# A change to a kernel

A Trainium2 kernel in raw Bass. Each change is traced through the code before it is run; then its result is given, and at the end why.

## The inputs

From the reference program:

~~~python
D_MODEL = 1024
BATCH = 1
SEQ = 512
DEPTH = 1
RWKV_HEADS = 8
RWKV_HEAD = 64
RWKV_W = RWKV_HEADS * RWKV_HEAD
DIFF_HEADS = 4
DIFF_QK = 64
DIFF_V = 2 * DIFF_QK
DIFF_W = DIFF_HEADS * DIFF_V
MIX_W = RWKV_W + DIFF_W
DECAY_LORA = 64
ICLR_LORA = 64
GATE_LORA = 160
RWKV_COLS = [RWKV_W, RWKV_W, RWKV_W, DECAY_LORA, ICLR_LORA, GATE_LORA]
SHIFT_COLS = sum(RWKV_COLS)
DIFF_COLS = [DIFF_HEADS * 2 * DIFF_QK, DIFF_HEADS * 2 * DIFF_QK, DIFF_W]
PROJ_W = SHIFT_COLS + sum(DIFF_COLS)
D_FF = 2816
FFN_RES = 0.5
Q_BLOCK = 128
NORM_EPS = 1e-6
GN_EPS = 64e-5
SUBLN_EPS = 1e-5
_first_inputs = first_inputs
_narrow_inputs = first_inputs
GRID_W = 64
CTX_LEN = 256
D_CONV = 1024
CONV_WIDTH = 31
N_HEADS = 8
QK_NOPE = 128
QK_ROPE = 64
V_DIM = 128
Q_LORA = 384
KV_LORA = 256
ROPE_THETA = 10000.0
ATTN_SCALE = (QK_NOPE + QK_ROPE) ** -0.5
D_FF_2 = ((8 * D_MODEL // 3 + 255) // 256) * 256
EPS = 1e-6
_OFF_Q = 2 * D_CONV
_OFF_KV = _OFF_Q + Q_LORA
_OFF_KR = _OFF_KV + KV_LORA
def setup_inputs(seed=0):
    out = dict(first_inputs(seed))
    for name, value in second_inputs(seed + 1).items():
        if name != "x":
            out[name + "_2"] = value
    for name, value in third_inputs(seed + 2).items():
        if name != "x":
            out[name + "_3"] = value
    return out
def setup_inputs(seed=0):
    import zlib
    import numpy as np
    out = dict(_drawn_inputs(seed))
    spreads = {}
    factors = {'g_q_2': 3.362,
     'g_kv_2': 3.874,
     'ln1_g_3': 2.697,
     'p_3': 5.81,
     'ln1_b_3': 6.504,
     'ple_gate_w_3': 8.0,
     'ple_proj_w_3': 5.798}
    for name, (base, spread) in spreads.items():
        noise = np.random.default_rng([zlib.crc32(name.encode()), seed]).standard_normal(out[name].shape)
        drawn = base * np.exp(spread * noise) if base else spread * noise
        out[name] = __import__('jax').numpy.asarray(drawn.astype(out[name].dtype))
    for name, factor in factors.items():
        out[name] = (out[name] * factor).astype(out[name].dtype)
    return out
~~~

## The kernel

This version passes the check below. Parts that the changes do not touch are left out, as marked.

~~~python
import itertools
from contextlib import ExitStack, contextmanager
import concourse.bass as bass
from concourse import mybir
F32 = mybir.dt.float32
F32R = mybir.dt.float32r
ALU = mybir.AluOpType
ACT = mybir.ActivationFunctionType
AX = mybir.AxisListType
P = 128
SEQ = 512
TT = SEQ // P
CTX = 256
KEYS = CTX + SEQ
# ... lines 15 to 55 left out
        self.first, self.rest = first, rest
# ... lines 57 to 67 left out
    first = SEM_SETS[_uses[0] % 2]
# ... lines 69 to 77 left out
def macro(nc, first=None, counted=True):
    first = first or MACRO_SETS[_uses[1] % 2]
# ... lines 80 to 83 left out
        def sem(name):
            s = ctx.enter_context(nc.semaphore(f"{name}_{used[0]}", first + used[0]))
            used[0] += 1
            assert first + used[0] <= (MACRO_SETS + SEM_SETS)[1 + (first >= 150)]
            return s
        m.sem = sem
# ... lines 90 to 106 left out
def keep_busy(k, pe, bank, n, cols=slice(0, SEQ)):
    moving = k.mats[:, 0:4, :].rearrange("p m n -> p (m n)")
    for _ in range(n):
        pe.matmul(k.ps[:, bank, cols], mat(k, "ones"), moving[:, cols], start=True, stop=True)
# ... lines 111 to 133 left out
    g0 = k.chunk
    k.chunk += n
    with stage(k.nc, "acc_free", *sems) as (block, acc_free, *more):
        S = Kit()
        S.acc_free = acc_free
        S.more = more
        @block.sync
        def _(sp):
            for c in range(g0, g0 + n):
                next_load(k, sp, c)
        @block.scalar
        def _(act):
            for i in range(n):
                next_hi(k, act, g0 + i)
                evac_act(act, i // unroll, i % unroll, S)
        @block.vector
        def _(dve):
            dve.sem_inc(acc_free, banks)
            for name, first in credits:
                dve.sem_inc(more[sems.index(name)], first)
            for i in range(n):
                next_lo(k, dve, g0 + i)
                evac_dve(dve, i // unroll, i % unroll, S)
        if pool is not None:
            @block.gpsimd
            def _(gp):
                pool(gp, S)
# ... lines 161 to 192 left out
        def at(eng, j, b, S):
            if b % per == per - 1:
                fl = b // per
                evac(eng, j * tiles + fl, j * (tiles // 2) + fl // 2, fl % banks, S)
# ... lines 197 to 202 left out
    def __init__(self, k, ctx, n, h, banks, evac_act, evac_dve, first=104):
        self.k, self.n, self.h, self.banks = k, n, h, banks
        self.evac_act, self.evac_dve = evac_act, evac_dve
        self.g0, self.at = k.chunk, 0
# ... lines 207 to 263 left out
        sq = ctx.enter_context(k.nc.sbuf_tensor(k.name("sq"), [P, 2, n], F32))
# ... lines 265 to 270 left out
        def _(pe):
            if center:
                for t in range(nt):
                    mm = pe.matmul(mean, mat(k, "ones"), src[:, t, :], start=t == 0, stop=t == nt - 1)
                mm.then_inc(mean_ready, 1)
            for t in range(nt):
                pe.wait_ge(sq_ready, t + 1)
                pe.matmul(total, mat(k, "ones"), sq[:, t % 2, :], start=t == 0,
                          stop=t == nt - 1).then_inc(sq_used, 1)
# ... lines 280 to 354 left out
        def _(dve):
            dve.scalar_tensor_tensor(dst[:, :, :], y[:, :, :], half, dst[:, :, :],
                                     ALU.mult, ALU.add).then_inc(added, 1)
# ... lines 358 to 360 left out
        def _(act):
            for t in range(nt):
                act.activation(dst[0][:, t0 + t, :], src[:, t, :], ACT.Copy).then_inc(hi_ready, 1)
        @block.vector
        def _(dve):
            for t in range(nt):
                dve.wait_ge(hi_ready, t + 1)
                dve.tensor_tensor(dst[1][:, t0 + t, :], src[:, t, :], dst[0][:, t0 + t, :].bitcast(F32),
                                  ALU.subtract).then_inc(lo_ready, 1)
# ... lines 370 to 383 left out
        self.k, self.x, self.gain, self.h, self.sq, self.tmp, self.rs = k, x, gain, h, sq, tmp, rs
# ... lines 385 to 397 left out
        act.activation(self.rs, self.tmp, ACT.Exp, scale=-0.5).then_inc(self.rs_ready, 1)
# ... lines 399 to 447 left out
        act.activation(self.rs, self.tmp, ACT.Exp, scale=-0.5).then_inc(self.rs_ready, 1)
# ... lines 449 to 474 left out
    def pe_lead(self, pe, g0, outs, between=None):
# ... lines 476 to 501 left out
    def __init__(self, k, m, x, sq, tmp, rs, bank, eps=1e-6):
        self.k, self.x, self.sq, self.tmp, self.rs, self.bank, self.eps = k, x, sq, tmp, rs, bank, eps
# ... lines 504 to 514 left out
        act.activation(self.rs, self.tmp, ACT.Exp, scale=-0.5).then_inc(self.rs_ready, 1)
# ... lines 516 to 540 left out
        self.g0 = k.chunk
# ... lines 542 to 598 left out
        self.k, self.tiles, self.rows, self.ring, self.free = k, tiles, rows, ring, free
# ... lines 600 to 637 left out
    def __init__(self, k, m, kt, src, gain, x, y, sq, acc, tmp, a, bank, lead=None, src_ready=None,
                 free=(), mod=None):
        self.k, self.kt, self.src, self.gain, self.x, self.y = k, kt, src, gain, x, y
        self.sq, self.acc, self.tmp, self.a, self.bank = sq, acc, tmp, a, bank
        self.lead, self.src_ready, self.free, self.mod = lead, src_ready, free, mod
        self.per = (kt + 7) // 8
        self.g0 = k.chunk
# ... lines 645 to 705 left out
        act.activation(self.a, self.tmp, ACT.Exp, scale=-0.5).then_inc(self.a_ready, 1)
# ... lines 707 to 901 left out
        self.g0 = k.chunk
# ... lines 903 to 953 left out
        jobs = [(src, dst, T) for src, dst in pairs for T in range(TT)]
        @block.tensor
        def _(pe):
            for n, (src, dst, T) in enumerate(jobs):
                if n >= 4:
                    pe.wait_ge(copied, n - 3)
                for c in range(4):
                    mm = pe.transpose(k.ps[:, n % 4, c * P:(c + 1) * P],
                                      src[:, c, T * P:(T + 1) * P], mat(k, "ident"))
                mm.then_inc(turned, 1)
            keep_busy(k, pe, 4, 1)
        @block.scalar
        def _(act):
            for n, (src, dst, T) in enumerate(jobs):
                act.wait_ge(turned, n + 1)
                act.activation(dst[:, T, :], k.ps[:, n % 4, :], ACT.Copy).then_inc(copied, 1)
# ... lines 970 to 973 left out
        def _(dve):
            dve.tensor_tensor(lam[:, 0:1], col(k, "lam", 0), col(k, "lam", 1), ALU.mult).then_inc(prod, 1)
            dve.tensor_tensor(lam[:, 1:2], col(k, "lam", 2), col(k, "lam", 3), ALU.mult).then_inc(prod, 1)
            dve.wait_ge(exped, 1)
            dve.tensor_tensor(lam[:, 4:5], lam[:, 3:4], lam[:, 2:3], ALU.subtract).then_inc(lam_ready, 1)
            dve.wait_ge(lam_ready, 1)
            dve.tensor_scalar(lam[:, 5:6], lam[:, 4:5], -LAMBDA_INIT, None, ALU.add).then_inc(lam_ready, 1)
            dve.tensor_scalar(lam[:, 6:7], col(k, "subln"), 1.0 - LAMBDA_INIT, None,
                              ALU.mult).then_inc(lam_ready, 1)
        @block.tensor
        def _(pe):
            pe.wait_ge(prod, 2)
            pe.matmul(k.ps[:, 4, 0:2], mat(k, "ones"), lam[:, 0:2], start=True, stop=True).then_inc(summed, 1)
            for T in range(TT):
                for c in range(4):
                    mm = pe.transpose(k.ps[:, T, c * P:(c + 1) * P], v[:, c, T * P:(T + 1) * P], mat(k, "ident"))
                mm.then_inc(turned, 1)
            keep_busy(k, pe, 5, 1)
        @block.scalar
        def _(act):
            act.wait_ge(summed, 1)
            act.activation(lam[:, 2:4], k.ps[:, 4, 0:2], ACT.Exp).then_inc(exped, 1)
            for T in range(TT):
                act.wait_ge(turned, T + 1)
                act.activation(vt[:, T, :], k.ps[:, T, :], ACT.Copy).then_inc(copied, 1)
class DiffAttention:
    JOBS = [(h, i) for h in range(4) for i in range(TT)]
    STEPS = 2 * len(JOBS) + 2
    def __init__(self, k, ctx, q, kk, vt, yd, s, pt, st, neg_lam):
        self.k, self.q, self.kk, self.vt, self.yd = k, q, kk, vt, yd
        self.s, self.pt, self.st, self.neg_lam = s, pt, st, neg_lam
        self.at = 0
# ... lines 1006 to 1020 left out
        k, jobs = self.k, self.JOBS
# ... lines 1022 to 1053 left out
        k, s, st = self.k, self.s, self.st
# ... lines 1055 to 1062 left out
                dve.tensor_tensor(k.ps[:, 4:6, w - P:w], k.ps[:, 4:6, w - P:w], bcast_mid(mat(k, "after"), 2), ALU.add)\
# ... lines 1064 to 1082 left out
        k, jobs, s, st = self.k, self.JOBS, self.s, self.st
# ... lines 1084 to 1120 left out
        def _(sp):
            sp.dma_start(lora[:, :], lora_d).then_inc(loaded, 16)
            bg.sp(sp, gaps)
# ... lines 1124 to 1241 left out
        self.k, self.at, self.xt, self.at_ready, self.parts = k, at, xt, at_ready, parts
# ... lines 1243 to 1320 left out
def rwkv_matrices_and_inverses(k, rw, a_t, b_t, v_tok, tri, arb, rv, y, xt, tmp, diff):
    r, key = rw[:, 3:7, :], rw[:, 7:11, :]
    am = rw[:, 0, :].rearrange("p (a n) -> p a n", a=2)
    jobs = [(c, q, T) for c in range(4) for q in range(2) for T in range(TT)]
# ... lines 1325 to 1328 left out
    with stage(k.nc, *names, *more) as (block, mats_ready, am_ready, at_ready, arb_ready, v_ready, kept, *sems):
# ... lines 1330 to 1349 left out
        def _(gp):
            for c in range(4):
                for l in range(inv.LEVELS):
                    inv.gp(gp, c, l)
        @block.tensor
        def _(pe):
            products(pe, 0)
            for n, (c, q, T) in enumerate(jobs):
# ... lines 1358 to 1362 left out
                hp, hc = slice(64 * q, 64 * q + 64), slice(c * P + 64 * q, c * P + 64 * q + 64)
# ... lines 1364 to 1404 left out
        def _(act):
            for n, (c, q, T) in enumerate(jobs):
                hp, hc = slice(64 * q, 64 * q + 64), slice(c * P + 64 * q, c * P + 64 * q + 64)
                if level(n):
                    inv.act(act, c - 1, level(n))
                act.wait_ge(v_ready, n + 1)
                act.activation(rv[:, T, hc], k.ps[:, 7, 0:64], ACT.Copy).then_inc(kept, 1)
                act.activation(y[hp, c, T * P:(T + 1) * P], k.ps[hp, 7, P:2 * P], ACT.Copy).then_inc(kept, 1)
                diff.act(act, gaps[n])
            for l in range(inv.LEVELS):
                if l:
                    inv.act(act, 3, l)
                diff.act(act, gaps[last + l])
def rwkv_scan_and_finish(k, rw, a_t, pc, v_tok, b_tok, k_tok, xt, arb, rv, y, yd, lam, g_up, g_up_d,
# ... lines 1419 to 1421 left out
    with macro(nc, first=104, counted=False) as m:
# ... lines 1423 to 1429 left out
        block = m.block
        AS, U = (0, 5), (1, 6)
        def rows(j):
# ... lines 1433 to 1435 left out
        def head(h):
# ... lines 1437 to 1452 left out
        def _(sp):
            sp.dma_start(g_up[:, :, :], g_up_d.rearrange("p (a n) -> p a n", a=2)).then_inc(loaded, 16)
            sp.wait_ge(loaded, 16)
        @block.gpsimd
        def _(gp):
            for c in range(4):
                gp.tensor_tensor(sq_d[:, c, :], yd[:, c, :], yd[:, c, :], ALU.mult).then_inc(squared, 1)
        @block.tensor
        def _(pe):
            for j in range(8):
# ... lines 1463 to 1481 left out
                if j < 7:
                    for h in range(8):
                        c, hp, hc = head(h)
                        pe.matmul(k.ps[hp, 2, c * 64:c * 64 + 64], k_tok[tp, T, hc], v_tok[tp, T, hc],
                                  start=h < 2, stop=False, skip_group_check=True)
                    for h in range(8):
                        c, hp, hc = head(h)
# ... lines 1489 to 1501 left out
                for h in range(8):
                    c, hp, hc = head(h)
# ... lines 1504 to 1627 left out
def mixer(k, rw, qkv, yd, bg, rs, lora_d, g_up_d):
# ... lines 1629 to 1631 left out
    v_tok, sig, b_t, a_t, sq = (four(n, kb) for n, kb in (
        ("v_tok", 30), ("sig", 94), ("b_t", 102), ("a_t", 110), ("sq", 118)))
# ... lines 1634 to 1638 left out
    vt, s, pt, rv, y, arb, xt = (four("vt", 62), four("scores", 70), four("probs_t", 78), four("rv", 86),
                                 four("y", 94), at(k, "arb", 118, [P, 8, TT, 64]), at(k, "xt", 126, [P, 8, TT, 64]))
    lam, st = at(k, "lam", 135, [P, 8]), at(k, "softmax_stats", 135.25, [P, 4, 8])
# ... lines 1642 to 1655 left out
def at(k, name, kb, shape, dtype=F32):
    return k.nc.alloc_sbuf_tensor_at(k.name(name), shape, dtype, offset=k.arena + int(kb * 1024))
def parts(k, name, kb, n):
    return at(k, name + "_hi", kb, [P, n, SEQ], F32R), at(k, name + "_lo", kb + 2 * n, [P, n, SEQ], F32R)
def block_rings(k, kb=120):
    sg, up, sq = (at(k, n, kb + o, [P, 2, SEQ]) for n, o in (("sg", 0), ("up", 4), ("sq", 8)))
    acc, a, rs = (at(k, n, kb + o, [P, SEQ]) for n, o in (("acc", 12), ("a", 14), ("rs", 16)))
    return sg, up, sq, acc[:, :], a[:, :], rs[:, :]
def first_feed_forward(k, x, vecs, mats, x_t, rw, hm):
    nc = k.nc
    gain = lambda name: (lambda t: col(k, name, t))
    sg, up, sq, acc, a, rs = block_rings(k, 126)
    first, rest_hi, rest_lo = parts(k, "mid", 62, 8), at(k, "mid_rest_hi", 0, [P, FFT - 8, SEQ], F32R), \
# ... lines 1669 to 1671 left out
    rows, ring = at(k, "c_rows", 94, [P, 2 * D]), at(k, "mod_ring", 102, [P, 2, CHUNK])
# ... lines 1673 to 1707 left out
        def _(gp):
            for i, e in enumerate((1e-6, 64e-5, 1e-5, 10.397207708399179)):
                gp.memset(k.epsb[:, i:i + 1], e).then_inc(eps_made, 1)
            down.pool_add(gp)
# ... lines 1712 to 1750 left out
        def _(pe):
            pe.wait_ge(ones_in, 16)
            glu.pe(pe)
            down.pe(pe)
            proj.pe(pe)
    return rs2
def second_feed_forward(k, x, rw, yd, modx, modc, gains):
    nc = k.nc
    gain = lambda name: (lambda t: col(k, name, t))
    sg, up, sq, acc, a, rs = block_rings(k)
    cat, h, mid = parts(k, "cat", 54, DT), parts(k, "h", 88, DT), parts(k, "mid", 0, FFT)
    y_mix, y = at(k, "y_mix", 30, [P, DT, SEQ]), at(k, "y", 104, [P, DT, SEQ])
    rows, ring = at(k, "c_rows", 88, [P, 2 * D]), at(k, "mod_ring", 96, [P, 2, CHUNK])
# ... lines 1764 to 1777 left out
        def _(sp):
            mixed.sp(sp)
            glu.sp(sp)
            down.sp(sp)
        @m.block.scalar
        def _(act):
            for t in range(DT):
                copies.act_tile(act, t)
            mixed.act(act)
            feed.act_ready(act, glu.g0)
            act.preload_act_table_set("silu_and_others")
            glu.act(act)
            act.wait_ge(gains_made, 1)
            down.act(act)
            for t in range(DT):
                act.wait_ge(down.x_ready, t + 1)
                factor.act_tile(act, t)
            factor.act_factor(act)
        @m.block.vector
        def _(dve):
            dve.tensor_scalar(k.half[:, DT:2 * DT], k.vecs[:, VEC["ffn2_post_g"]:VEC["ffn2_post_g"] + DT], 0.5, None,
                              ALU.mult).then_inc(gains_made, 1)
            for t in range(DT):
                copies.dve_tile(dve, t)
            mixed.dve(dve)
            mixed.dve_add(dve)
            glu.dve(dve)
            down.dve(dve)
            down.dve_add(dve)
            dve.wait_ge(mod.used, mod.sums(len(mod.tiles)))
            modulation(k, dve, gains_made, modx, modc, gains)
        @m.block.gpsimd
        def _(gp):
            mixed.pool_add(gp)
        @m.block.tensor
        def _(pe):
            mixed.pe(pe)
            glu.pe(pe)
            down.pe(pe)
            pe.wait_ge(mod.used, mod.sums(len(mod.tiles)))
            keep_busy(k, pe, 7, 3)
            for t in range(DT):
                factor.pe_square(pe, t)
            keep_busy(k, pe, 7, 3)
# ... lines 1822 to 1839 left out
CONV_ORDER = [t for t in range(TAPS) if t != HALO] + [HALO]
def conv_tap(k, dve, u, acc, tile, n, done, after):
    tap = CONV_ORDER[n]
# ... lines 1843 to 1850 left out
    else:
        out = row[:, HALO:HALO + SEQ] if n == TAPS - 1 else acc[:, :]
        dve.scalar_tensor_tensor(out, row[:, tap:tap + SEQ], w, acc[:, :], ALU.mult, ALU.add)\
           .then_inc(done, 1)
def modulation(k, dve, made, modx, modc, gains):
# ... lines 1856 to 1860 left out
    for i, (m, scale, g) in enumerate(((modx, 8, "g_mix"), (modc, 8, "g_mix"), (modx, 32, "g_ffn"))):
        dve.scalar_tensor_tensor(gains[:, i * DT:(i + 1) * DT], m[:, scale:scale + DT], 1.0,
                                 k.vecs[:, VEC[g]:VEC[g] + DT], ALU.add, ALU.mult).then_inc(made, 1)
class Shift:
# ... lines 1865 to 1870 left out
    def act_hi(self, act, t):
        act.wait_ge(self.val_ready, t + 1)
        act.activation(self.h[0][:, t, :], self.val(t), ACT.Identity, bias=self.shift(t)).then_inc(self.hi, 1)
    def dve_lo(self, dve, t):
        dve.wait_ge(self.hi, t + 1)
# ... lines 1876 to 1882 stand in the diff
    with macro(k.nc) as m:
        xf = Shift(k, m, lambda t: x[:, t, :], gx, lambda t: modx[:, t:t + 1], rs,
                   lambda t: val[:, t % 2, :], hx)
        cf = Shift(k, m, lambda t: cx[:, t, :], gc, lambda t: modc[:, t:t + 1], rs_c,
                   lambda t: cx[:, t, :], hc)
        landed, saved, zeroed, sig, u_ready, tap = (m.sem(n) for n in (
            "ctx_landed", "x_saved", "zeroed", "sig_ready", "u_ready", "tap_done"))
        csq_ready, csq_used, clog, crs, gate_done = (m.sem(n) for n in (
            "ctx_sq", "ctx_sq_used", "ctx_log", "ctx_rs", "gate_done"))
        g0 = k.chunk
        k.chunk += 32
        @m.block.sync
        def _(sp):
            sp.dma_start(cx[:, :, :], ctx_d.rearrange("p (t n) -> p t n", n=CTX)).then_inc(landed, 16)
            for i in range(32):
                next_load(k, sp, g0 + i)
                if i == 3:
                    sp.dma_start(x_saved, x[:, :, :]).then_inc(saved, 16)
            sp.wait_ge(saved, 16)
        @m.block.gpsimd
        def _(gp):
            gp.memset(u[:, :, 0:HALO], 0.0).then_inc(zeroed, 1)
            gp.memset(u[:, :, HALO + SEQ:], 0.0).then_inc(zeroed, 1)
# ... lines 1906 to 1965 left out
        def _(dve):
# ... lines 1967 to 1975 left out
            for i in range(32):
# ... lines 1977 to 1987 left out
                if 12 <= i < 16:
                    for t in (2 * (i - 12), 2 * (i - 12) + 1):
                        cf.dve_val(dve, t)
                for n in range(at, at + FRONT_TAPS[i]):
                    if taps[n][1] == 0:
# ... lines 1993 to 2000 stand in the diff
    spans = ((0, CTX), (CTX, KEYS))
    gq, gkv = lambda t: col(k, "g_q", t), lambda t: col(k, "g_kv", t)
# ... lines 2003 to 2013 stand in the diff
        per_chunk = [2] * 6 + [8] * 2 + [6] * 2
        last_of = list(itertools.accumulate(per_chunk))
        def produced(eng, o):
            c = sum(e <= o for e in last_of)
            if o + 1 == last_of[c]:
                eng.wait_ge(k.chunk_done, g0 + 6 + c + 1)
            else:
                eng.wait_ge(out_done, o + 1 - c)
        def finished(mm, o):
            if o + 1 in last_of:
                mm.then_inc(k.chunk_done, 1)
            else:
                mm.then_inc(out_done, 1)
        @m.block.sync
        def _(sp):
            sp.dma_start(table[:, :, :], rope_d.rearrange("p (a n) -> p a n", a=2)).then_inc(table_in, 16)
# ... lines 2030 to 2044 stand in the diff
                if n < 4:
                    pe.wait_ge(q_left, n + 1)
                else:
                    pe.wait_ge(kv_done, 6)
                pe.wait_ge(kv_log, 2)
                if n == 4:
                    pe.wait_ge(q_left, 7)
                    keep_busy(k, pe, ring[0], 3)
                if n >= 2:
                    pe.wait_ge(sin_ready, n - 1)
                pe.matmul(k.ps[:, (2, 4)[n % 2], :], mat(k, "swap"), ropes[n], start=True, stop=True)\
                  .then_inc(swapped, 1)
            for i in range(3):
                pe.wait_ge(k.split_ready, g0 + i + 1)
                for t in range(DT):
                    mm = products(k, pe, g0 + i, k.ps[:, i, :], hx[0][:, t, :], hx[1][:, t, :], t * P,
                                  t == 0, t == DT - 1)
                mm.then_inc(k.chunk_done, 1)
            for b in range(3):
# ... lines 2064 to 2067 left out
                for t in range(DT):
                    products(k, pe, c, k.ps[:, kv_bank[b][0], 0:CTX], hc[0][:, t, :], hc[1][:, t, :], t * P,
# ... lines 2070 to 2143 left out
        def _(act):
# ... lines 2145 to 2154 left out
            for i in range(3):
# ... lines 2156 to 2158 left out
                act.activation(q_parts[0][:, i, :], qa[:, i, :], ACT.Copy, scale=gq(i)).then_inc(q_hi, 1)
                if i == 2:
                    act.wait_ge(q_sum, 1)
                act.activation(sq[:, i % 2, :], qa[:, i, :], ACT.Square).then_inc(q_sq, 1)
            for b in range(3):
                next_hi(k, act, g0 + 3 + b)
                dst = kr[:, :] if b == 2 else kv[:, b, :]
                act.activation(dst[:, 0:CTX], k.ps[:, kv_bank[b][0], 0:CTX], ACT.Copy).then_inc(kv_done, 1)
                act.activation(dst[:, CTX:KEYS], k.ps[:, kv_bank[b][1], :], ACT.Copy).then_inc(kv_done, 1)
                if b == 0:
                    act.wait_ge(q_sum, 3)
                    act.activation(rs_q, k.ps[:, 3, :], ACT.Ln, bias=k.eps[1e-6], scale=1.0 / 384).then_inc(q_log, 1)
                    act.wait_ge(q_log, 1)
                    act.activation(rs_q, rs_q, ACT.Exp, scale=-0.5).then_inc(q_rs, 1)
                    kv_squares(0)
            kv_squares(1)
            for i in range(6):
                next_hi(k, act, g0 + 6 + i)
                if i == 1:
# ... lines 2178 to 2181 left out
                    act.activation(rs_kv[:, 0:CTX], k.ps[:, 2, 0:CTX], ACT.Ln, bias=k.eps[1e-6], scale=1.0 / 256)\
                       .then_inc(kv_log, 1)
                    act.activation(rs_kv[:, CTX:KEYS], k.ps[:, 4, :], ACT.Ln, bias=k.eps[1e-6], scale=1.0 / 256)\
                       .then_inc(kv_log, 1)
                    act.wait_ge(kv_log, 2)
                    act.activation(rs_kv, rs_kv, ACT.Exp, scale=-0.5).then_inc(kv_rs, 1)
                if i in (2, 3):
# ... lines 2189 to 2194 stand in the diff
                    for a, e in spans:
# ... lines 2196 to 2201 stand in the diff
            for b in range(2):
                for T in range(6):
                    produced(act, o)
                    act.activation(vt[:, T, b * 512:(b + 1) * 512], bank(o), ACT.Copy).then_inc(k_left, 1)
                    o += 1
                next_hi(k, act, g0 + 14 + b)
        @m.block.vector
        def _(dve):
            def rope(n):
                x = ropes[n]
                dve.wait_ge(swapped, n + 1)
# ... lines 2213 to 2217 left out
                if n >= 2:
                    dve.wait_ge(roped, n - 1)
                dve.tensor_tensor(turned[:, n % 2, :], k.ps[:, (2, 4)[n % 2], :], table[:, 1, :], ALU.mult)\
                   .then_inc(sin_ready, 1)
                dve.tensor_tensor(x, x, table[:, 0, :], ALU.mult).then_inc(cos_ready, 1)
# ... lines 2223 to 2228 stand in the diff
            for i in range(16):
                next_lo(k, dve, g0 + i)
                if i < 3:
                    dve.wait_ge(q_hi, i + 1)
                    dve.scalar_tensor_tensor(q_parts[1][:, i, :], qa[:, i, :], gq(i),
                                             q_parts[0][:, i, :].bitcast(F32), ALU.mult, ALU.subtract)\
# ... lines 2235 to 2237 left out
                if 6 <= i < 12:
                    for g in range(2):
                        o = 2 * (i - 6) + g
                        produced(dve, o)
                        dst = qr[:, o, :] if o < 4 else qn[:, o - 4, :]
                        dve.tensor_tensor(dst, bank(o), rs_q, ALU.mult).then_inc(q_left, 1)
                if i == 7:
                    dve.wait_ge(kv_rs, 1)
                    for b in range(2):
                        dve.scalar_tensor_tensor(kv[:, b, :], kv[:, b, :], gkv(b), rs_kv, ALU.mult, ALU.mult)\
                           .then_inc(kv_val, 1)
                if i in (8, 9):
                    b = i - 8
                    dve.wait_ge(kv_hi, b + 1)
                    dve.tensor_tensor(kv_parts[1][:, b, :], kv[:, b, :], kv_parts[0][:, b, :].bitcast(F32),
                                      ALU.subtract).then_inc(kv_lo, 1)
                if i == 9:
                    rope(0)
                    rope(1)
                if i == 11:
# ... lines 2258 to 2307 stand in the diff
                if n:
                    pe.wait_ge(pt_ready, n)
                for j in range(6):
# ... lines 2311 to 2322 stand in the diff
                dve.tensor_reduce(st[:, b, 0:1], bank2(2 * b), AX.X, ALU.max).then_inc(max_ready, 1)
                dve.wait_ge(max_ready, n + 1)
                if n >= 2:
# ... lines 2326 to 2338 stand in the diff
                h, i = jobs[n]
# ... lines 2340 to 2348 stand in the diff
                    act.wait_ge(turned, n - 1)
# ... lines 2350 to 2360 stand in the diff
        if more is None:
            dve.tensor_tensor(o, tile_at(other, f), k.ps[:, bank, :], ALU.mult).then_inc(S.acc_free, 1)
            return
        dve.tensor_tensor(o, tile_at(other, f), k.ps[:, bank, :], ALU.mult).then_inc(S.more[0], 1)
        dve.wait_ge(S.more[0], f + 1)
        dve.tensor_tensor(o, o, tile_at(more, f), ALU.add).then_inc(S.acc_free, 1)
    return dve_evac
def second_block(k, x, rs, modx, modc, gains, ctx_d, rope_d):
# ... lines 2369 to 2371 left out
    u, acc, kr = at(k, "u", 0, [P, DT, SEQ + 2 * HALO]), at(k, "conv_acc", 17, [P, SEQ]), at(k, "kr", 19, [P, KEYS])
    scratch, gates = at(k, "scratch", 22, [P, 2 * KEYS + 6 * SEQ]), at(k, "gates", 40, [P, 16, SEQ])
    with nc.sbuf_tensor("attention_place", [P, 144 * 256], F32):
        sq, val, sg = (at(k, n, kb, [P, 2, SEQ]) for n, kb in (("sq", 140), ("val", 132), ("sg", 128)))
        hx = parts(k, "hx", 80, DT)
        hc = at(k, "hc_hi", 112, [P, DT, CTX], F32R), at(k, "hc_lo", 120, [P, DT, CTX], F32R)
        cx, rs_c = at(k, "ctx_x", 64, [P, DT, CTX]), at(k, "ctx_factor", 138, [P, CTX])
        conv_and_gates(k, x, modx, modc, gains, rs, u, acc, gates, hx, hc, cx, sg, val, sq, rs_c[:, :], ctx_d, x_saved)
        kv = scratch[:, 0:2 * KEYS].rearrange("p (a n) -> p a n", a=2)
        qa = scratch[:, 2 * KEYS:2 * KEYS + 3 * SEQ].rearrange("p (a n) -> p a n", a=3)
        rs_kv = scratch[:, 2 * KEYS:3 * KEYS]
        qn, qr = x, at(k, "qr", 72, [P, 4, SEQ])
        q_parts = at(k, "qa_hi", 134, [P, 3, SEQ], F32R), at(k, "qa_lo", 34, [P, 3, SEQ], F32R)
        kv_parts = at(k, "kv_hi", 80, [P, 2, KEYS], F32R), at(k, "kv_lo", 86, [P, 2, KEYS], F32R)
# ... lines 2386 to 2395 stand in the diff
        merge_branches(k, x, u, gates, modx, factor_rs[:, :], x_saved)
        h = gated_feed_forward(k, x, modx, gf, factor_rs[:, :], pool_in)
    return h, pool_in
def merge_branches(k, x, u, gates, modx, rs, x_saved):
    oh = parts(k, "o", 80, DT)
# ... lines 2401 to 2403 left out
    sq, rs_c, tmp = at(k, "conv_sq", 22, [P, 4, SEQ]), at(k, "conv_factor", 30, [P, SEQ]), at(k, "conv_log", 32, [P, SEQ])
# ... lines 2405 to 2413 left out
        g0 = k.chunk
        k.chunk += 24
        @m.block.sync
        def _(sp):
            for i in range(24):
                next_load(k, sp, g0 + i)
                if i == 0:
                    sp.wait_ge(copies.lo, DT)
                    sp.dma_start(x[:, :, :], x_saved).then_inc(x_in, 16)
            sp.wait_ge(x_in, 16)
# ... lines 2424 to 2569 left out
def gated_feed_forward(k, x, modx, gain, rs, pool_in):
    sg, up, sq, acc, a, _ = block_rings(k)
# ... lines 2572 to 2586 left out
        g0 = k.chunk
# ... lines 2588 to 2590 left out
        def _(sp):
            for c in range(g0, gp0 + 4):
                next_load(k, sp, c)
        @m.block.gpsimd
        def _(gp):
            gp.wait_ge(k.chunk_done, gp0)
            gp.memset(pool_in[:, :, 0:16], 0.0).then_inc(zeroed, 1)
# ... lines 2598 to 2755 left out
def norm_tiles(k, tiles, gain, scale, eps, ones="ones", bg=Idle(), slices=0, place=None):
# ... lines 2757 to 2760 left out
        sq, lg, rs = place or (sb("sq"), sb("lg"), sb("rs"))
        block, sq_ready, sum_ready, log_ready, rs_ready, done = ctx.enter_context(
            stage(k.nc, "sq_ready", "sum_ready", "log_ready", "rs_ready", "done"))
        gaps = bg.gaps(*[slices] * (n_tiles // 4))
        @block.sync
        def _(sp):
            bg.sp(sp, gaps)
        @block.tensor
        def _(pe):
            for n in range(n_tiles):
                pe.wait_ge(sq_ready, n + 1)
                if n >= 4:
                    pe.wait_ge(log_ready, n - 3)
                pe.matmul(k.ps[:, n % 4, :], mat(k, ones), sq[:, n % 4, :], start=True, stop=True)\
                  .then_inc(sum_ready, 1)
                if n % 4 == 3:
                    bg.pe(pe, gaps[n // 4])
# ... lines 2778 to 2798 left out
        def _(dve):
            for n in range(n_tiles):
                dve.wait_ge(rs_ready, n + 1)
                dve.scalar_tensor_tensor(tiles[n], tiles[n], gain(n), rs[:, n % 4, :],
                                         ALU.mult, ALU.mult).then_inc(done, 1)
                if n % 4 == 3:
                    bg.dve(dve, gaps[n // 4])
# ... lines 2806 to 2808 left out
def branches_front(k, h, qkv, pool_in, mix, k_tok, v_tok, beta, nbeta, g, egc, ekg, egl, mix_d, mix_saved):
# ... lines 2810 to 2812 left out
    pre, sq = at(k, "pre", 117, [P, 4, SEQ + 3]), at(k, "norm_sq", 125.25, [P, 2, SEQ])
# ... lines 2814 to 2821 left out
    pool_chunk, g0 = b0 + 1 + POOL_AT, b0 + 26
# ... lines 2823 to 2830 left out
    with macro(k.nc, 107) as m:
        ba_kept, pre_ready, tap_done, silu_done = (m.sem(n) for n in ("ba_kept", "pre_ready", "tap_done", "silu_done"))
# ... lines 2833 to 2841 left out
        turned, copied, scaled = (m.sem(n) for n in ("turned", "copied", "scaled"))
        @m.block.sync
        def _(sp):
            for c in range(b0, b0 + 34):
                next_load(k, sp, c)
            sp.wait_ge(mixed, DT)
            sp.dma_start(mix_d, mix[:, :, :]).then_inc(mix_saved, 16)
# ... lines 2849 to 3022 left out
        def _(dve):
# ... lines 3024 to 3062 left out
            for i in range(DT):
# ... lines 3064 to 3087 left out
                if i == 3:
                    dve.wait_ge(rows_turned, 1)
                    rows = k.ps[:, 6, :].rearrange("p (c n) -> p c n", n=64)
# ... lines 3091 to 3127 left out
        def _(sp):
            for gap in gaps + closing:
                bg.sp(sp, gap)
# ... lines 3131 to 3275 left out
        self.k, self.x, self.sq, self.mean, self.rs, self.eps = k, x, sq, mean, rs, eps
# ... lines 3277 to 3280 left out
        mm = pe.matmul(self.k.ps[:, bank, :], mat(self.k, "ones"), self.x[:, t, :], start=t == 0, stop=t == DT - 1)
# ... lines 3282 to 3301 left out
        act.activation(self.rs, self.rs, ACT.Exp, scale=-0.5).then_inc(self.rs_ready, 1)
    def dve_centre(self, dve, t):
        dve.tensor_tensor(self.x[:, t, :], self.x[:, t, :], self.mean, ALU.subtract).then_inc(self.centred, 1)
def delta_scan_and_close(k, q, key, k_tok, v_tok, xt, attn, beta, egc, egl, o, gate, h, mix_d, p_d, out, bg, slices):
# ... lines 3306 to 3312 left out
    half = FF3T // 2
    mid = parts(k, "mid3", 80, half)
    relu, sq = at(k, "relu", 64, [P, 4, SEQ]), at(k, "ln_sq", 72, [P, 2, SEQ])
# ... lines 3316 to 3321 left out
    turned = lambda ap: ap.rearrange("p (a n) -> p a n", n=P)
# ... lines 3323 to 3327 left out
    g0 = k.chunk
# ... lines 3329 to 3341 left out
    with macro(k.nc, 150) as m, ExitStack() as ctx:
        (seen_added, seen_sum, shift_ready, front_shifted, back_shifted, all_added, tail_sq, sq_added, tail_mean,
         tail_power, mean_ready, square_ready, var_ready, factor, tail_centred, pe_centred) = (
            ctx.enter_context(k.nc.semaphore("tail_" + n, 107 + i)) for i, n in enumerate(tail))
# ... lines 3346 to 3542 left out
        def _(gp):
            gp.memset(s2[:, 0, :, :], 0.0).then_inc(zeroed, 1)
            for j in range(7):
                if j:
                    gp.wait_ge(s_ready, j)
                    gp.wait_ge(o_done, j)
                else:
                    gp.wait_ge(zeroed, 1)
                gp.tensor_tensor(s2[:, (j + 1) % 2, :, :], s2[:, j % 2, :, :], bcast_last(egl[:, j, :], P),
                                 ALU.mult).then_inc(decayed, 1)
# ... lines 3553 to 3851 left out
def bass_three_blocks(nc, wstream, vecs, mats, x_t, lora, g_up, c_rows, wmod, ctx_t, rope_t, p_t, out):
# ... lines 3853 to 3860 left out
    with ExitStack() as ctx:
        sb = lambda n, s, d=F32: ctx.enter_context(nc.sbuf_tensor(n, s, d))
        k.ps = ctx.enter_context(nc.psum_tensor("ps", [P, 8, 512], F32))
# ... lines 3864 to 3866 left out
        k.landed = [ctx.enter_context(nc.semaphore(f"landed{s}", 248 + s)) for s in range(RAW)]
        k.chunk_done, k.hi_ready, k.split_ready = (
            ctx.enter_context(nc.semaphore(n, 252 + i)) for i, n in enumerate(("chunk_done", "w_hi_ready", "w_split")))
# ... lines 3870 to 3874 left out
        k.half = sb("half_gains", [P, 2 * DT])
# ... lines 3876 to 3883 left out
            def _(sp):
                last = k.chunk
                for s in range(RAW):
                    sp.wait_ge(k.landed[s], 16 * len(range(s, last, RAW)))
# ... lines 3888 to 3933 left out
    part = lambda s: (a // (2 * s) == b // (2 * s)) & (a // s % 2 == 0) & (b // s % 2 == 1)
# ... lines 3935 to 4006 left out
    assert [c.shape[1] for c in cols] == [c for _, c in VEC_COLS]
# ... lines 4008 to 4037 left out
~~~

## The check

Each version is built for the chip and then run in the instruction-level simulator with its race detector on. The run must end, and the outputs must be finite and agree with the reference within bounds. A version can fail by a data race, a semaphore race, a deadlock, NaN or inf, wrong values, a read of memory that it has not written, or a refusal by the build. The simulator fills memory that was never written with NaN and refuses most reads of bytes that still belong to an earlier tile.

## Change 1, to the kernel above

~~~diff
--- before.py
+++ after.py
@@ -1876,7 +1876,7 @@
         dve.scalar_tensor_tensor(self.h[1][:, t, :], self.val(t), self.shift(t), self.h[0][:, t, :].bitcast(F32),
                                  ALU.add, ALU.subtract).then_inc(self.lo, 1)
 FRONT_TAPS = [0, 0, 1, 1] + [3] * 8 + [1] * 4 + [5] * 15 + [0]
-HEAD_LEAD, HEAD_TAPS = 11, [2] * 3 + [4] * 3 + [0] * 4 + [1, 2] + [8] * 3 + [0]
+HEAD_LEAD, HEAD_TAPS = 11, [2] * 3 + [4] * 3 + [0] * 4 + [1, 2, 5, 8, 8, 0]
 def conv_and_gates(k, x, modx, modc, gains, rs, u, acc, gates, hx, hc, cx, sg, val, csq, rs_c, ctx_d, x_saved):
     gx, gc = (lambda t, i=i: gains[:, i * DT + t:i * DT + t + 1] for i in range(2))
     taps = [(n // TAPS, n % TAPS) for n in range(DT * TAPS)]
@@ -1993,8 +1993,8 @@
                         dve.wait_ge(u_ready, taps[n][0] + 1)
                     conv_tap(k, dve, u, acc, *taps[n], tap, n if n else None)
                 at += FRONT_TAPS[i]
-def latent_heads(k, hx, hc, qa, kv, kr, kr_odd, q_parts, kv_parts, qn, qr, kn, vt, table, sq, rs_q, rs_kv, turned,
-                 rope_d, u, acc):
+def latent_heads(k, hx, hc, qa, kv, kr, kr_parts, q_parts, kv_parts, qn, qr, qs, kn, vt, table, sq, rs_q, rs_kv,
+                 turned, rope_d, u, acc):
     taps = [(n // TAPS, n % TAPS) for n in range(DT * TAPS)][sum(FRONT_TAPS):]
     ring = (5, 6, 7, 0, 1, 3)
     bank = lambda o: k.ps[:, ring[o % 6], :]
@@ -2003,11 +2003,11 @@
     ropes = [qr[:, t, :] for t in range(4)] + [kr[:, CTX:KEYS]]
     with macro(k.nc) as m:
         (table_in, qa_done, q_hi, q_lo, q_sq, q_sum, q_log, q_rs, kv_done, kv_sq, kv_sum, kv_log, kv_rs, kv_val,
-         kv_hi, kv_lo, out_done, q_left, k_left, swapped, sin_ready, cos_ready, roped, tap, cleared, odd_ready,
-         even_ready) = (m.sem(n) for n in (
+         kv_hi, kv_lo, out_done, q_left, k_left, swapped, sin_ready, cos_ready, roped, tap, qr_hi, qr_lo, kr_hi,
+         kr_lo) = (m.sem(n) for n in (
              "table_in", "qa_done", "q_hi", "q_lo", "q_sq", "q_sum", "q_log", "q_rs", "kv_done", "kv_sq", "kv_sum",
              "kv_log", "kv_rs", "kv_val", "kv_hi", "kv_lo", "out_done", "q_left", "k_left", "swapped", "sin_ready",
-             "cos_ready", "roped", "tap_done", "odd_cleared", "odd_ready", "even_ready"))
+             "cos_ready", "roped", "tap_done", "rope_q_hi", "rope_q_lo", "rope_k_hi", "rope_k_lo"))
         g0 = k.chunk
         k.chunk += 16
         kv_bank = ((4, 5), (6, 7), (0, 1))
@@ -2030,15 +2030,7 @@
             for i in range(16):
                 next_load(k, sp, g0 + i)
             sp.wait_ge(table_in, 16)
-        @m.block.gpsimd
-        def _(gp):
-            gp.wait_ge(roped, 5)
-            gp.memset(kr_odd[0:64, :], 0.0).then_inc(cleared, 1)
-            gp.tensor_copy(kr_odd[64:P, :], kr[64:P, :]).then_inc(odd_ready, 1)
-            gp.wait_ge(odd_ready, 1)
-            gp.memset(kr[64:P, :], 0.0).then_inc(even_ready, 1)
-            gp.wait_ge(cleared, 1)
-            gp.wait_ge(even_ready, 1)
+        even, odd = slice(0, 64), slice(64, P)
         @m.block.tensor
         def _(pe):
             def swap(n):
@@ -2189,6 +2181,13 @@
                     b = i - 2
                     act.wait_ge(kv_val, b + 1)
                     act.activation(kv_parts[0][:, b, :], kv[:, b, :], ACT.Copy).then_inc(kv_hi, 1)
+            def rope_q_hi(n):
+                act.wait_ge(roped, n + 1)
+                act.wait_ge(k.chunk_done, g0 + 12)
+                if n == 3:
+                    act.wait_ge(qr_lo, 4)
+                for half, head in ((even, 2 * n), (odd, 2 * n + 1)):
+                    act.activation(qs(head)[half, :], qr[half, n, :], ACT.Copy).then_inc(qr_hi, 1)
             o = 12
             for b in range(2):
                 for g in range(4):
@@ -2196,6 +2195,13 @@
                         produced(act, o)
                         act.activation(kn[:, 4 * b + g, a:e], bank(o)[:, 0:e - a], ACT.Copy).then_inc(k_left, 1)
                         o += 1
+                    if b == 0 and g < 3:
+                        rope_q_hi(g)
+                    elif b == 0:
+                        act.wait_ge(roped, 5)
+                        act.activation(kr_parts[0], kr, ACT.Copy).then_inc(kr_hi, 1)
+                    elif g == 0:
+                        rope_q_hi(3)
                 next_hi(k, act, g0 + 12 + b)
             act.wait_ge(q_left, 12)
             act.wait_ge(roped, 5)
@@ -2223,6 +2229,11 @@
                 dve.wait_ge(sin_ready, n + 1)
                 dve.wait_ge(cos_ready, n + 1)
                 dve.tensor_tensor(x, x, turned[:, n % 2, :], ALU.add).then_inc(roped, 1)
+            def rope_q_lo(n):
+                for i, (half, other, head) in enumerate(((even, odd, 2 * n), (odd, even, 2 * n + 1))):
+                    dve.wait_ge(qr_hi, 2 * n + i + 1)
+                    dve.tensor_tensor(qs(head)[other, :], qr[half, n, :], qs(head)[half, :].bitcast(F32),
+                                      ALU.subtract).then_inc(qr_lo, 1)
             for n in range(HEAD_LEAD):
                 conv_tap(k, dve, u, acc, *taps[n], tap, n if n else None)
             at = HEAD_LEAD
@@ -2258,50 +2269,62 @@
                     rope(2)
                     rope(3)
                     rope(4)
+                if i == 12:
+                    dve.wait_ge(kr_hi, 1)
+                    dve.tensor_tensor(kr_parts[1], kr, kr_parts[0].bitcast(F32), ALU.subtract).then_inc(kr_lo, 1)
+                    rope_q_lo(3)
                 for n in range(at, at + HEAD_TAPS[i]):
                     conv_tap(k, dve, u, acc, *taps[n], tap, n if n else None)
                 at += HEAD_TAPS[i]
-def mla_attention(k, qn, qr, kn, kr, vt, scratch, st, u, acc):
+                if i == 11:
+                    for n in range(3):
+                        rope_q_lo(n)
+            dve.wait_ge(qr_lo, 8)
+            dve.wait_ge(kr_lo, 1)
+def mla_attention(k, qn, qs, kn, kr_parts, vt, p, pt, st, u, acc):
     nc = k.nc
     with ExitStack() as ctx:
-        p = scratch[:, 0:2 * KEYS].rearrange("p (a n) -> p a n", a=2)
-        pt = scratch[:, 2 * KEYS:].rearrange("p (a n) -> p a n", a=6)
         names = ("scores_ready", "max_ready", "neg_ready", "exp_ready", "rec_ready", "p_ready", "turned",
                  "pt_ready", "out_ready", "out_used", "tap_done")
         (block, scores_ready, max_ready, neg_ready, exp_ready, rec_ready, p_ready, turned, pt_ready,
          out_ready, out_used, tap_done) = ctx.enter_context(stage(nc, *names))
         jobs = [(h, i) for h in range(8) for i in range(TT)]
+        pairs = [(h, slice(256 * f, 256 * f + 256)) for h in range(8) for f in range(2)]
         bank2 = lambda b: k.ps[:, b:b + 2, :].rearrange("p a n -> p (a n)")[:, 0:KEYS]
         taps = [(n // TAPS, n % TAPS) for n in range(DT * TAPS)][sum(FRONT_TAPS) + HEAD_LEAD + sum(HEAD_TAPS):]
-        share = [(8 if n > 1 else 5) if n % TT == 1 else 1 for n in range(len(jobs))]
-        share[0] += len(taps) - sum(share)
-        assert share[0] >= 0
+        share = [len(taps) * (n + 1) // len(jobs) - len(taps) * n // len(jobs) for n in range(len(jobs))]
         def scores(pe, n):
             h, i = jobs[n]
-            qs = slice(i * P, (i + 1) * P)
+            rows = slice(i * P, (i + 1) * P)
             if n >= 2:
                 pe.wait_ge(exp_ready, n - 1)
             for b, (a, e) in enumerate(((0, 512), (512, KEYS))):
                 out = k.ps[:, 2 * (n % 2) + b, 0:e - a]
-                pe.matmul(out, qn[:, h, qs], kn[:, h, a:e], start=True, stop=False)
-                mm = pe.matmul(out, qr[:, h // 2, qs], kr[h % 2][:, a:e], start=False, stop=True)
+                pe.matmul(out, qn[:, h, rows], kn[:, h, a:e], start=True, stop=False)
+                pe.matmul(out, qs(h)[:, rows], kr_parts[1][:, a:e], start=False, stop=False)
+                mm = pe.matmul(out, qs(h)[:, rows], kr_parts[0][:, a:e], start=False, stop=True)
             mm.then_inc(scores_ready, 1)
-        def output(pe, h):
-            pe.wait_ge(pt_ready, TT * (h + 1))
-            if h >= 2:
-                pe.wait_ge(out_used, h - 1)
-            for j in range(6):
-                mm = pe.matmul(k.ps[:, 6 + h % 2, :], vt[:, j, h * P:(h + 1) * P], pt[:, j, :],
+        def output(pe, r, part):
+            h, rows = pairs[r]
+            if part == 0:
+                pe.wait_ge(pt_ready, 2 * r + 2)
+                if r >= 2:
+                    pe.wait_ge(out_used, r - 1)
+            for j in range(3 * part, 3 * part + 3):
+                mm = pe.matmul(k.ps[:, 6 + r % 2, 0:256], vt[:, j, h * P:(h + 1) * P], pt[:, j, rows],
                                start=j == 0, stop=j == 5)
-            mm.then_inc(out_ready, 1)
+            if part:
+                mm.then_inc(out_ready, 1)
         @block.tensor
         def _(pe):
             scores(pe, 0)
-            for n, (h, i) in enumerate(jobs):
+            for n in range(len(jobs)):
                 if n + 1 < len(jobs):
                     scores(pe, n + 1)
-                if n and i == 0:
-                    output(pe, h - 1)
+                if n < 2:
+                    keep_busy(k, pe, 7, 2)
+                else:
+                    output(pe, n // 2 - 1, n % 2)
                 if n + 1 == len(jobs):
                     keep_busy(k, pe, 0, 2)
                 pe.wait_ge(p_ready, n + 1)
@@ -2311,12 +2334,17 @@
                     mm = pe.transpose(bank2(4)[:, j * P:(j + 1) * P], p[:, n % 2, j * P:(j + 1) * P],
                                       mat(k, "ident"))
                 mm.then_inc(turned, 1)
-            output(pe, 7)
+            for part in range(2):
+                output(pe, len(pairs) - 1, part)
             keep_busy(k, pe, 0, 2)
         @block.vector
         def _(dve):
+            def convolve(first, end):
+                for m in range(first, end):
+                    conv_tap(k, dve, u, acc, *taps[m], tap_done, m if m else None)
             for n in range(len(jobs)):
                 b = n % 2
+                at, end = sum(share[:n]), sum(share[:n + 1])
                 dve.wait_ge(scores_ready, n + 1)
                 if n:
                     dve.wait_ge(neg_ready, n)
@@ -2326,13 +2354,12 @@
                     dve.wait_ge(exp_ready, n - 1)
                 dve.tensor_scalar(st[:, b, 1:2], st[:, b, 0:1], -MLA_SCALE, None, ALU.mult)\
                    .then_inc(neg_ready, 1)
-                for m in range(sum(share[:n]), sum(share[:n + 1])):
-                    conv_tap(k, dve, u, acc, *taps[m], tap_done, m if m else None)
+                convolve(at, at + 1)
                 dve.wait_ge(exp_ready, n + 1)
+                if n >= 2:
+                    dve.wait_ge(p_ready, n - 1)
                 dve.reciprocal(st[:, b, 3:4], st[:, b, 2:3]).then_inc(rec_ready, 1)
-                dve.wait_ge(rec_ready, n + 1)
-                dve.tensor_scalar(p[:, b, :], p[:, b, :], st[:, b, 3:4], None, ALU.mult)\
-                   .then_inc(p_ready, 1)
+                convolve(at + 1, end)
         @block.scalar
         def _(act):
             def keep(n):
@@ -2340,9 +2367,10 @@
                 act.wait_ge(turned, n + 1)
                 act.activation(pt[:, :, i * P:(i + 1) * P], bank2(4).rearrange("p (a n) -> p a n", n=P),
                                ACT.Copy).then_inc(pt_ready, 1)
-            def keep_output(h):
-                act.wait_ge(out_ready, h + 1)
-                act.activation(qn[:, h, :], k.ps[:, 6 + h % 2, :], ACT.Copy).then_inc(out_used, 1)
+            def keep_output(r):
+                h, rows = pairs[r]
+                act.wait_ge(out_ready, r + 1)
+                act.activation(qn[:, h, rows], k.ps[:, 6 + r % 2, 0:256], ACT.Copy).then_inc(out_used, 1)
             for n in range(len(jobs)):
                 act.wait_ge(neg_ready, n + 1)
                 if n >= 2:
@@ -2350,11 +2378,13 @@
                 act.activation(p[:, n % 2, :], bank2(2 * (n % 2)), ACT.Exp, bias=st[:, n % 2, 1:2],
                                scale=MLA_SCALE, accum_out=st[:, n % 2, 2:3]).then_inc(exp_ready, 1)
                 if n:
-                    if jobs[n - 1][1] == 0 and n > 1:
-                        keep_output(jobs[n - 1][0] - 1)
                     keep(n - 1)
+                act.wait_ge(rec_ready, n + 1)
+                act.activation(p[:, n % 2, :], p[:, n % 2, :], ACT.Copy, scale=st[:, n % 2, 3:4]).then_inc(p_ready, 1)
+                if n >= 3 and n % 2:
+                    keep_output(n // 2 - 1)
             keep(len(jobs) - 1)
-            keep_output(7)
+            keep_output(len(pairs) - 1)
 def scaled_by(k, other, dst, more=None):
     def dve_evac(dve, f, half, bank, S):
         o = tile_at(dst, f)
@@ -2386,10 +2416,13 @@
         kn, vt = at(k, "kn", 92, [P, 8, KEYS]), at(k, "vt", 116, [P, 6, D])
         table, rs_q, turned = at(k, "rope", 128, [P, 2, SEQ]), at(k, "q_factor", 132, [P, SEQ]), \
             at(k, "turned", 140, [P, 2, SEQ])
-        kr_odd = at(k, "kr_odd", 141, [P, KEYS])
-        latent_heads(k, hx, hc, qa, kv, kr, kr_odd, q_parts, kv_parts, qn, qr, kn, vt, table, sq, rs_q[:, :], rs_kv,
-                     turned, rope_d, u, acc)
-        mla_attention(k, qn, qr, kn, (kr, kr_odd), vt, scratch, at(k, "mla_stats", 140, [P, 2, 8]), u, acc)
+        kr_parts = at(k, "kr_hi", 141, [P, KEYS], F32R)[:, :], at(k, "kr_lo", 19, [P, KEYS], F32R)[:, :]
+        qs_places = at(k, "rope_q", 28, [P, 6, SEQ], F32R), at(k, "rope_q_last", 72, [P, 2, SEQ], F32R)
+        qs = lambda h: qs_places[h // 6][:, h % 6, :]
+        latent_heads(k, hx, hc, qa, kv, kr[:, :], kr_parts, q_parts, kv_parts, qn, qr, qs, kn, vt, table, sq,
+                     rs_q[:, :], rs_kv, turned, rope_d, u, acc)
+        p, pt = at(k, "p", 22, [P, 2, KEYS]), at(k, "p_turned", 80, [P, 6, SEQ])
+        mla_attention(k, qn, qs, kn, kr_parts, vt, p, pt, at(k, "mla_stats", 140, [P, 2, 8]), u, acc)
     factor_rs = at(k, "ffn_factor", 136, [P, SEQ])
     pool_in = at(k, "pool_in", 80, [P, 4, 16 + SEQ])
     with nc.sbuf_tensor("branches_place", [P, 144 * 256], F32):
~~~

### Trace

1. The hunks, in order.
   - HEAD_TAPS entries 12 and on change.
   - `latent_heads` takes `kr_parts` and `qs`. Three semaphores go and four come.
   - The gpsimd block that zeroed `kr` and built `kr_odd` goes.
   - ACT gains `rope_q_hi` and `kr_hi` in the `kn` loop. DVE gains `rope_q_lo` and `kr_lo`.
   - `mla_attention`: new `p` (22 KiB) and `pt` (80 KiB), even tap shares, three matmuls per score span, outputs in pairs of row blocks (banks 6 and 7), `keep_busy` on bank 7, softmax scaling moved from DVE to ACT.
   - New tiles: `kr_hi` 141, `kr_lo` 19, `rope_q` 28, `rope_q_last` 72.

2. Tap counts. The new HEAD_TAPS has 3+3+4+6 = 16 entries, sum 6+12+0+24 = 42. FRONT_TAPS sums to 1+1+24+4+75 = 105. Of 8*31 = 248 taps, 248-105-11-42 = 90 remain. The shares telescope to 90 over 32 jobs, each 2 or 3, so `convolve(at, at + 1)` never passes `end`. The slice in `mla_attention` uses the same sums, so no tap is lost.

3. Semaphores: 27 names become 28. The bound in `macro` is `first + used[0] <= ...`; the values of MACRO_SETS and SEM_SETS are left out. Nothing printed shows 28 to be too many.

4. Is the rope product still right without the zeros? Old heads used `qr` rows 0:64 with `kr[0:64]`, or rows 64:128 with `kr[64:P]`, so both halves of `kr` hold the shared key. Now an even head has hi in rows 0:64 and lo in 64:128; an odd head the reverse. Against `kr_parts[0]` and `[1]`, the sums give hi*kh+lo*kh+hi*kl+lo*kl. That equals the old product, so the removed memsets are not needed.

5. Places in the arena.
   - `rope_q` is 28 to 40 KiB. It covers `qa` (28-34), `rs_kv` (28-31) and `qa_lo` (34-40).
   - ACT waits `k.chunk_done, g0 + 12`, so chunks through g0+11, all 12 q outputs, have read `qa_lo`.
   - `rs_kv` was last read by the DVE instructions behind `kv_val`; ACT waited for `kv_val` 2 at i = 2, 3.
   - `qa` readers precede the q products. These overwrites are ordered.

6. `rope_q_last` is 72 to 76, over `qr` tiles 0 and 1. Head 6 maps to `h // 6 = 1`, index 0. Does it destroy `qr` too soon? `if n == 3: act.wait_ge(qr_lo, 4)`: `rope_q_lo(0)` and `(1)` give two increments each, so both tiles have been read by DVE, which had itself waited for ACT's reads through `qr_hi`. Tile 3 at 78-80 is untouched.

7. `kr_hi` is 141 to 144, over `turned` and `sq` (140-144). ACT waits `roped, 5`; the last add has read `turned` by then, and `sq` sums came before `kv_log`. `mla_stats` at 140 takes 64 bytes. `vt` is 116 to 140. No overlap is left.

8. `kr_lo` at 19 is the same bytes as `kr`. `dve.wait_ge(kr_hi, 1)` puts ACT's read first, and the swap matmul's read precedes `roped` 5. The subtraction is elementwise at equal addresses and 4-byte elements, so it is a full in-place overlap. The `kr` context half, written by ACT, is behind `kv_done` 6, which PE waits before swap 4.

9. Deadlock in `latent_heads`. Outputs 12-19 belong to chunk g0+12, yet `next_hi(g0 + 12)` follows their evacuation. As the passing code ends, `next_hi(c)` must prepare ahead, so chunk g0+12 is split by `next_lo(g0 + 9)`. DVE at i = 11 runs `next_lo(g0 + 11)` first, then ropes 2-4, then two taps, then waits `qr_hi` 1..6. ACT gives these after g = 0, 1, 2, needing `roped` 1..3, already given. `kr_hi` needs `roped` 5, also given. PE must issue swaps 2-4 before any output that waits for an ACT evacuation behind `roped` 3 or 5; up to output 19 the six-bank ring needs only outputs up to 13 left, and ACT evacuates 12 and 13 before its first rope wait. At i = 12 DVE waits `qr_hi` 7, 8: ACT gives them after outputs 20, 21 of chunk 13, split by `next_lo(g0 + 10)`, issued earlier. `qr_lo` 4 came at i = 11. The order has no cycle; the exact swap lines are left out.

10. Operand rules for `rope_q_lo`: both inputs start on partition `half`, the output on the other half. The Trainium skill's hang model for VectorE asks for two SBUF inputs in different quadrants; here they agree, and a differing output quadrant only holds the instruction. `qs` and `kr_parts` are F32R written as F32R, and each matmul pairs F32R with F32R; the fp32 `qn`/`kn` matmul opens the group in the same bank. The Trainium skill does not say that one group may not mix these.

11. The softmax. ACT at n: exp n, `keep(n-1)`, wait `rec_ready` n+1, scale in place, `p_ready`. DVE waits `exp_ready` n+1 before the reciprocal, so ACT's read after its own write is closed through `rec_ready`. The write of `st[:, b, 3:4]` at n = 2 waits `p_ready` 1, the scaling of job 0. Exp n over `p[n % 2]` waits `turned` n-1. `p` at 22-28 replaces `kv`, in a new stage. A `[P,1]` scale with Copy is legal, as used for `gq(i)`.

12. PE trips.
    - n = 0, 1: `keep_busy` on bank 7, which output 1 first uses at n = 4.
    - n = 2: `output(0, 0)` waits `pt_ready` 2, that is `keep(1)`, done by ACT after exp 2, whose scores were issued at n = 1.
    - n = 3: part 1, `out_ready` 1; ACT's `keep_output(0)` follows scale 3.
    - n = 6: r = 2 waits `out_used` 1, given at ACT n = 3.
    - The tail: r = 15 waits `pt_ready` 32 and `out_used` 14, given at n = 29.
    Between the two parts PE writes only banks 0-5, so no `first_mm` clears the open group in bank 6 or 7.

13. `pt` reuse: `keep(4)` overwrites columns 0:128 read by output 0; ACT had waited `out_ready` 1 at n = 3, before `keep(4)` at n = 5. `keep(6)` at n = 7 follows `keep_output(1)` at n = 5. `pt` at 80-92 replaces `kv_parts` after the earlier macro. `keep_output(r)` overwrites `qn` rows whose scores (jobs 2r, 2r+1) ended before their exps. The final `keep_busy` on bank 0 at n = 31 follows `p_ready` 31, hence exp 30.

14. Weighing: no fault follows from the printed lines. The riskiest new access is the overwrite of live `qr` tiles by `rope_q_last`, closed by `act.wait_ge(qr_lo, 4)`. The remaining doubt is the unseen semaphore bound and the unseen swap placement. The forecast is a pass.

Verdict before the run: it passes the check (chance of passing: 82 in 100).

### Result

The version passed the check.

## Why change 1 passed

A near version failed with a data race:

~~~text
RaceCondition: Single-core race (core 0)
WRITE(kr_lo_105_12923) without proper synchronization with prior op READ(qr_94_12912) which is DVE instruction #1285, but this WRITE is only synchronized with DVE instructions through #1279.
Prior Instruction I-13905 : DVE TensorTensor wait:S[rope_q_hi_24]>=5 out=[dt.float32r@rope_q_106_12924_set+198656:[[3072, 64], [1, 512]]] in=[dt.float32@qr_94_12912_set+1024:[[2048, 64], [1, 512]], dt.float32@rope_q_106_12924_set+2048:[[3072, 64], [1, 512]]] op=AluOpType.subtract  update:S[rope_q_lo_25]++1
[cut]
~~~

From that version to this one:

~~~diff
--- before.py
+++ after.py
@@ -2417,5 +2417,5 @@
         table, rs_q, turned = at(k, "rope", 128, [P, 2, SEQ]), at(k, "q_factor", 132, [P, SEQ]), \
             at(k, "turned", 140, [P, 2, SEQ])
-        kr_parts = at(k, "kr_hi", 141, [P, KEYS], F32R)[:, :], at(k, "kr_lo", 76, [P, KEYS], F32R)[:, :]
+        kr_parts = at(k, "kr_hi", 141, [P, KEYS], F32R)[:, :], at(k, "kr_lo", 19, [P, KEYS], F32R)[:, :]
         qs_places = at(k, "rope_q", 28, [P, 6, SEQ], F32R), at(k, "rope_q_last", 72, [P, 2, SEQ], F32R)
         qs = lambda h: qs_places[h // 6][:, h % 6, :]
~~~

The place most open to breakage is where `kr_lo` lives. In the passing version it is at 19, exactly over `kr`. Its write is `dve.tensor_tensor(kr_parts[1], kr, kr_parts[0].bitcast(F32), ALU.subtract)`, behind `dve.wait_ge(kr_hi, 1)`. ACT issues `kr_hi` after `act.wait_ge(roped, 5)`, so the rope writes and the swap read of `kr` are complete, and so is ACT's own read.

The near version put the 3 KiB at 76 to 79 KiB. `qr` starts at 72 with 2 KiB tiles, so this covers tile 2 and half of tile 3. The message names the pair: the prior read waits `rope_q_hi` >= 5 and reads `qr` at element 1024, that is the first subtraction of `rope_q_lo(2)`. The later `kr_lo` write is ordered with DVE only through #1279, not #1285, because `kr_hi` depends on no `qr_lo` increment. By program order the write also precedes `rope_q_lo(3)`, which reads tile 3; that is a second fault there, not run to its values.

The rule, from the message: for the race detector, two DVE instructions on the same bytes, one of them a write, need a semaphore path or an explicit drain between them; queue order does not count. The skill's VectorE page too does not take queue order as making a read right after a write safe; it does not treat a write after a read. The passing placement removes the shared bytes.

On a chip. No chip run of this version is shown, and a pass in the simulator leaves that open.

The trace in hindsight. Step 8 decided it: it puts `kr_lo` on `kr` and cites `dve.wait_ge(kr_hi, 1)`. Step 14 named another access, `rope_q_last`, as riskiest; its `act.wait_ge(qr_lo, 4)` does close that.

Step 1 is false in "HEAD_TAPS entries 12 and on change": only index 12 changes, 8 to 5. Step 2's sums recount: 105, 42, 90.

Step 9 rests on a guess, "must prepare ahead", and on left-out swap lines. Step 3's bound is left out. The pass settles the bound in the build and the order of step 9 in the simulator, and step 10's doubt about fp32 and F32R in one group for the build and simulator only.

To carry over. When a change places a new tile over an older one, list every reader and writer of the old bytes, those on the writing engine included, and find the semaphore path or the drain from each to the new write; a wait that covers the source need not cover the old tenant.
